# A change to a kernel

A Trainium2 kernel in Tile for eight cores. Each change is traced through the code before it is run; then its result is given, and at the end why.

## The inputs

From the reference program:

~~~python
D_MODEL = 1024
BATCH = 1
SEQ = 2048
DEPTH = 1
GRID_W = 64
CTX_LEN = 256
EPS = 1e-6
HGRN_HEADS = 4
HGRN_DK = 128
HGRN_DV = 128
HGRN_W = HGRN_HEADS * HGRN_DK
HGRN_VW = HGRN_HEADS * HGRN_DV
HGRN_CHUNK = 64
SGU_HEADS = 4
SGU_HEAD_DIM = 128
SGU_W = SGU_HEADS * SGU_HEAD_DIM
SGU_CHUNK = 128
ROWS_PER_CHUNK = SGU_CHUNK // GRID_W
MIX_W = HGRN_VW + SGU_W
IN_W = 3 * HGRN_W + 2 * HGRN_VW + 2 * SGU_W
SPLIT_POINTS = (HGRN_W, 2 * HGRN_W, 3 * HGRN_W, 3 * HGRN_W + HGRN_VW,
                3 * HGRN_W + 2 * HGRN_VW, 3 * HGRN_W + 2 * HGRN_VW + SGU_W)
N_GROUPS = 4
EXPERTS_PER_GROUP = 8
N_EXPERTS = N_GROUPS * EXPERTS_PER_GROUP
TOP_K = 2
D_EXPERT = 512
MOE_BLOCK = 128
kernel_name = 'hybrid_hgrn2_sgu_hmoe_dit'
_first_inputs = setup_float32
_narrow_inputs = setup_float32
~~~

The reference program's inputs, by name, type and shape, before any split over the cores:

~~~text
x: bfloat16 [1, 2048, 1024]
c: bfloat16 [1, 1024]
ctx: bfloat16 [1, 256, 1024]
c_ctx: bfloat16 [1024]
norm1: bfloat16 [1, 1024]
norm2: bfloat16 [1, 1024]
w_mod: bfloat16 [1, 1024, 6144]
b_mod: bfloat16 [1, 6144]
w_in: bfloat16 [1, 1024, 3584]
lb_logits: bfloat16 [1, 2, 512]
hgrn_norm: bfloat16 [1, 512]
sgu_norm: bfloat16 [1, 512]
sgu_w: bfloat16 [1, 4, 128, 128]
sgu_b: bfloat16 [1, 4, 128]
w_out: bfloat16 [1, 1024, 1024]
w_group: bfloat16 [1, 1024, 4]
b_group: bfloat16 [1, 4]
w_router: bfloat16 [1, 1024, 32]
b_router: bfloat16 [1, 32]
w_gate: bfloat16 [1, 32, 1024, 512]
w_up: bfloat16 [1, 32, 1024, 512]
w_down: bfloat16 [1, 32, 512, 1024]
final_norm: bfloat16 [1024]
~~~

## The kernel

This version passes the check below. Parts that the changes do not touch are left out, as marked.

~~~python
import numpy as np
import ml_dtypes
import concourse.bass as bass
import concourse.tile as tile
from concourse import mybir
from concourse.kernels.custom_comms.mesh import tile_mesh_allgather_device, tile_mesh_alltoall_device
BF = mybir.dt.bfloat16
F32 = mybir.dt.float32
I32 = mybir.dt.int32
U32 = mybir.dt.uint32
U16 = mybir.dt.uint16
ALU = mybir.AluOpType
ACT = mybir.ActivationFunctionType
RG = [list(range(8))]
EPS = 1e-6
ALL = ("core_a", "core_b", "hbm")
def input_shard_spec():
    return {
        "x": (None, ALL, None),
        "w_gate": (None, None, None, None),
    }
def _consts():
    n = 256
    t = np.arange(n)[:, None]
    i = np.arange(n)[None, :]
    ch_t, ch_i = t // 64, i // 64
    A = ((ch_t == ch_i) & (t <= i)).astype(np.float32) - ((ch_t == ch_i) & (t % 64 <= 31)).astype(np.float32)
    lim = np.where(ch_i < 3, 64 * (ch_i + 1) + 31, 255)
    KT = ((t > i) & (t <= lim)).astype(np.float32)
    r = [64 * m + 31 for m in range(4)]
    G = np.stack([(np.arange(n) <= r[m]) for m in range(4)], 1).astype(np.float32)
    tt = np.arange(n)
    D = np.stack([(tt > r[0]) & (tt <= r[1]), (tt > r[1]) & (tt <= r[2]), (tt > r[2]) & (tt <= r[3]),
                  (tt > r[3])][1:] + [np.ones(n, bool)], 1).astype(np.float32)
    flip2 = lambda m: m[::-1, ::-1]
    Ab, KTb = flip2(A), flip2(KT)
    Gb = G[::-1, ::-1]
    Db = D[::-1]
    cols = {}
    parts = []
    off = 0
    def add(name, a):
        nonlocal off
        a = np.asarray(a, np.float32)
        assert a.shape[0] == 128
        cols[name] = (off, a.shape[1])
        off += a.shape[1]
        parts.append(a)
    add("I", np.eye(128))
    add("AA0", np.concatenate([A[:128, :128], -A[:128, :128]], 1))
    add("AA1", np.concatenate([Ab[:128, :128], -Ab[:128, :128]], 1))
    for d, K in ((0, KT), (1, KTb)):
        for a in range(2):
            for b in range(2):
                if a != b and (a < b) == (d == 0):
                    continue
                add(f"KT{d}{a}{b}", K[a * 128:(a + 1) * 128, b * 128:(b + 1) * 128])
    for d, (g, dd) in ((0, (G, D)), (1, (Gb, Db))):
        z = np.concatenate([g, dd], 1)
        for a in range(2):
            add(f"C{d}{a}", z[a * 128:(a + 1) * 128])
    p = np.arange(128)
    add("LT", (p[:, None] < p[None, :]))
    add("GT", (p[:, None] > p[None, :]))
    add("ONE", np.ones((128, 128)))
    same = (p[:, None] // 64) == (p[None, :] // 64)
    add("M0", same & (p[:, None] <= p[None, :]))
    add("M1", same & (p[:, None] >= p[None, :]))
    add("IOTA", np.broadcast_to(p[None, :], (128, 128)))
    add("RT", np.broadcast_to(np.arange(16)[None, :, None], (128, 16, 16)).reshape(128, 256))
    add("GID", np.broadcast_to((np.arange(32) // 8)[None], (128, 32)))
    add("RST", np.broadcast_to((np.arange(64) % 16 != 0)[None], (128, 64)))
    add("GOFF", np.broadcast_to((np.arange(64) // 16 * 512)[None], (128, 64)))
    add("P", p[:, None])
    return cols, np.concatenate(parts, 1).astype(ml_dtypes.bfloat16)
def kernel(tc, ins, outs):
    nc = tc.nc
    cols, cnp = _consts()
    cdram = nc.inline_tensor(cnp, name="ctab")
    ptab = nc.inline_tensor((np.arange(128)[:, None] + np.array([0, 128])[None]).astype(np.int32), name="ptab")
    out = outs[0][0]
    pid = nc.sync.partition_id()
# ... lines 83 to 86 left out
    V, S, G_, T = nc.vector, nc.scalar, nc.gpsimd, nc.tensor
    H = nc.dram_tensor("h2_all", [2048, 1024], BF)
    YS = nc.dram_tensor("y_send", [2048, 1024], BF)
    YR = nc.dram_tensor("y_recv", [2048, 1024], BF)
    with tc.sbuf_pool(name="base", bufs=1) as base, tc.psum_pool(name="psum", bufs=8) as psp, \
            tc.sbuf_pool(name="wts", bufs=11) as wp:
        def ps(dt=F32):
            return psp.tile([128, 512 if dt == F32 else 1024], dt, name="bank", tag="bank")
        def chunk(k):
            return wp.tile([128, k, 4096 // k], BF, name="wchunk", tag="wchunk")
        cb = base.tile([128, cnp.shape[1]], BF, name="cb")
        def C(name, lo=0, n=None):
            o, w = cols[name]
            return cb[:, o + lo:o + (w if n is None else lo + n)]
        tc.keep_in_program_order(S.preload_act_table_set("exp_and_others"))
        SY = mybir.DependencyInfo(mybir.DependencyClass.Sync, mybir.DependencyReason.DATA)
        chain = []
        def ld(out, in_, w=3, after=None):
            d = nc.sync.dma_start(out=out, in_=in_)
            if len(chain) >= w:
                tc.add_manual_dep(d.ins, chain[-w].ins.name, SY, reason="pace")
            if after is not None:
                tc.add_manual_dep(d.ins, after.ins.name, SY, reason="after")
            chain.append(d)
            return d
        x_sb = base.tile([128, 2, 1024], BF, name="x_sb")
        ptb = base.tile([128, 2], I32, name="ptb")
        epst = base.tile([128, 1], F32, name="epst")
        V.memset(epst[:], EPS)
        small = lambda shape, dt, name: base.tile(shape, dt, name=name)
        from contextlib import ExitStack
        late_stack = ExitStack()
        with tc.sbuf_pool(name="pa", bufs=1) as pa:
            zs = ExitStack()
            pz = zs.enter_context(tc.sbuf_pool(name="pz", bufs=1))
            rows = pa.tile([128, 128], BF, name="rows")
            ctx_sb = pz.tile([128, 2, 1024], BF, name="ctx_sb")
            wma = wp.tile([128, 8, 256], BF, name="wma", tag="wchunk")
            wcx = pz.tile([128, 8, 320], BF, name="wcx")
# ... lines 126 to 142 left out
            vec = pa.tile([128, 96], F32, name="vec")
            V.tensor_copy(vec[:], rT[:, 0:96])
            sg = pa.tile([128, 16], F32, name="sg")
            S.activation(sg[:], vec[:, 0:16], ACT.Tanh, scale=0.5)
            sil = pa.tile([128, 2, 8], BF, name="sil")
            silt = pa.tile([128, 16], F32, name="silt")
# ... lines 149 to 151 left out
            mod = pa.tile([128, 2, 48], F32, name="mod")
            def modpart(nm, w, nj, b0):
# ... lines 154 to 158 left out
                mloc = pa.tile([128, 2 * nj], F32, name="mloc" + nm)
                V.tensor_copy(mloc[:], mps[:, 0:2 * nj])
                mall = pa.tile([128, 8, 2 * nj], F32, name="mall" + nm)
# ... lines 162 to 167 left out
            h1T = pa.tile([128, 8, 256], BF, name="h1T")
            hcT = pz.tile([128, 8, 256], BF, name="hcT")
            A1 = pa.tile([128, 2, 8], F32, name="A1")
# ... lines 171 to 174 left out
            W = {}
            def ldw(nm, src):
                W[nm] = chunk(8)
                for k in range(0, 8, 4):
                    ld(W[nm][:, k:k + 4], src[:, k:k + 4])
# ... lines 180 to 187 left out
            wsg = pa.tile([128, 4, 128], BF, name="wsg")
            ld(wsg[:], ins["sgu_w"][0].rearrange("h i j -> i h j"))
            bsg = pa.tile([128, 4, 128], BF, name="bsg")
            ld(bsg[:], ins["sgu_b"][0].partition_broadcast(128))
            wr = base.tile([128, 8, 36], BF, name="wr")
            ld(wr[:, :, 0:4], ins["w_group"][0].rearrange("(k p) f -> p k f", p=128))
            ld(wr[:, :, 4:36], ins["w_router"][0].rearrange("(k p) f -> p k f", p=128))
            brow = base.tile([1, 36], BF, name="brow")
            ld(brow[:, 0:4], ins["b_group"][:, :])
            ld(brow[:, 4:36], ins["b_router"][:, :])
            ld(ptb[:], ptab[:, :])
# ... lines 199 to 202 left out
            def rms(src, ncol, tag):
                ssq = pa.tile([128, 1], F32, name="ssq" + tag)
                junk = pa.tile([128, 1024], BF, name="junk", tag="junk", bufs=1)
                S.activation(junk[:, 0:ncol], src, ACT.Square, scale=ncol ** -0.5, accum_out=ssq[:])
                r = pa.tile([128, 1], F32, name="rst" + tag)
                S.activation(r[:], ssq[:], ACT.Ln, bias=epst[:])
                S.activation(r[:], r[:], ACT.Exp, scale=-0.5)
                return r
            for nm, src, dst, a in (("x", x_sb, h1T, 0), ("c", ctx_sb, hcT, 1)):
                xn = pz.tile([128, 2, 1024], BF, name="xn", tag="xn", bufs=2)
# ... lines 213 to 225 left out
            def log_gates(zps, lf, lk, n):
                ab = pz.tile([128, 512], F32, name="ab", tag="ab", bufs=2)
                S.activation(ab[:, 0:n], zps, ACT.Abs)
                ex = pz.tile([128, 512], F32, name="ex", tag="ex", bufs=2)
                S.activation(ex[:, 0:n], ab[:, 0:n], ACT.Exp, scale=-1.0)
                ln = pz.tile([128, 512], F32, name="ln", tag="ln", bufs=2)
                S.activation(ln[:, 0:n], ex[:, 0:n], ACT.Ln, bias=1.0)
                V.scalar_tensor_tensor(lf, zps, 0.0, ln[:, 0:n], ALU.min, ALU.subtract)
                V.tensor_tensor(lk, lf, zps, ALU.subtract)
            lf = pz.tile([128, 2, 2, 512], BF, name="lf")
            lk = pz.tile([128, 2, 2, 512], BF, name="lk")
# ... lines 237 to 243 left out
            vt = pa.tile([128, 2, 512], BF, name="vt")
            vz = pz.tile([128, 2, 4, 2, 128], BF, name="vz")
# ... lines 246 to 254 left out
            lfc = pz.tile([128, 2, 256], BF, name="lfc")
            lkc = pz.tile([128, 2, 256], BF, name="lkc")
            ic = pz.tile([128, 2, 64], BF, name="ic")
# ... lines 258 to 263 left out
            ktc = pz.tile([128, 2, 256], BF, name="ktc")
# ... lines 265 to 279 left out
            st = pz.tile([128, 2, 8, 64], F32, name="st")
# ... lines 281 to 290 left out
            gx = pa.tile([128, 2, 4, 8], F32, name="gx")
            S.activation(gx[:].rearrange("p a b c -> p (a b c)"), gp[:, 0:64], ACT.Exp)
            kt = pz.tile([128, 2, 2, 512], BF, name="kt")
# ... lines 294 to 301 left out
            spt = pa.tile([128, 2, 4, 3, 128], BF, name="spt")
            snd = pz.tile([128, 8, 2, 66], BF, name="snd")
# ... lines 304 to 321 left out
            rcv = pz.tile([128, 8, 2, 66], BF, name="rcv")
# ... lines 323 to 329 left out
            snd2 = pz.tile([128, 8, 2, 64], BF, name="snd2")
            V.tensor_copy(snd2[:].rearrange("p r d e -> p d r e"), st[:])
            rcv2 = pa.tile([128, 2, 8, 64], BF, name="rcv2")
            tile_mesh_alltoall_device(tc, rcv2[:], snd2[:], "R P S d e -> S P d R e", replica_groups=RG)
            qT = pa.tile([128, 4, 256], BF, name="qT")
# ... lines 335 to 342 left out
            E = pa.tile([128, 2, 4, 2, 2, 128], BF, name="E")
            qd = pa.tile([128, 2, 4, 256], BF, name="qd")
            qc = pa.tile([128, 2, 4, 256], BF, name="qc")
# ... lines 346 to 362 left out
            sc = pa.tile([128, 2, 2, 4, 128], BF, name="sc")
            zrow = pz.tile([1, 128], BF, name="zrow")
# ... lines 365 to 382 left out
            ls = ExitStack()
            pl = ls.enter_context(tc.sbuf_pool(name="pl", bufs=1, reuse_waits="tile"))
            pr = late_stack.enter_context(tc.sbuf_pool(name="pr", bufs=1, side="right", reuse_waits="tile"))
            zt = pl.tile([128, 1024], BF, name="zt")
            V.memset(zt[:], 0.0)
            nc.sync.dma_start(out=YS[:, :].rearrange("(a p) f -> p a f", p=128), in_=zt[:].unsqueeze(1).to_broadcast([128, 16, 1024]))
            x2 = pr.tile([128, 2, 1024], F32, name="x2")
            bc = pr.tile([128, 5, 1024], BF, name="bc")
            h2 = pr.tile([128, 2, 1024], BF, name="h2")
            wst = pl.tile([128, 4, 128], BF, name="wst")
# ... lines 393 to 396 left out
            vn = pl.tile([128, 2, 512], BF, name="vn")
            gv = pl.tile([128, 2, 512], BF, name="gv")
# ... lines 399 to 403 left out
            gu = pl.tile([128, 4, 256], BF, name="gu")
            sgl = pa.tile([128, 4, 256], BF, name="sgl")
            hgain = pa.tile([128, 4], F32, name="hgain")
            V.tensor_scalar(hgain[:], vec[:, 40:44], 0.5, None, ALU.mult)
            for nm in ("g", "u"):
                for h2_ in range(2):
# ... lines 410 to 417 left out
                    else:
                        th = pl.tile([128, 512], BF, name="th", tag="th", bufs=2)
                        S.activation(th[:], qp[:], ACT.Tanh, scale=0.5)
                        tg = pl.tile([128, 512], BF, name="tg", tag="tg", bufs=2)
# ... lines 422 to 426 left out
            mixT = pl.tile([128, 8, 256], BF, name="mixT")
            for t in range(2):
# ... lines 429 to 433 left out
                for h in range(4):
                    mx = pl.tile([128, 128], BF, name="mx", tag="mx", bufs=4)
# ... lines 436 to 438 left out
            for h in range(4):
# ... lines 440 to 453 left out
                o2 = pl.tile([128, 256], BF, name="o2", tag="o2", bufs=2)
# ... lines 455 to 457 left out
                rr = pl.tile([128, 256], BF, name="rro", tag="rro", bufs=2)
                lnv = pa.tile([128, 256], F32, name="lno", tag="lno", bufs=2)
                S.activation(lnv[:], msp[:, 0:256], ACT.Ln, bias=epst[:])
                S.activation(rr[:], lnv[:], ACT.Exp, scale=-0.5)
                t1 = pl.tile([128, 256], BF, name="t1o", tag="t1o", bufs=2)
# ... lines 463 to 465 left out
            bvec = pl.tile([128, 5, 8], BF, name="bvec")
# ... lines 467 to 478 left out
            for t in range(2):
# ... lines 480 to 487 left out
                hm = pl.tile([128, 1024], F32, name="hm", tag="hm", bufs=2)
# ... lines 489 to 491 left out
        for t in range(2):
            tile_mesh_allgather_device(tc, H[t * 1024:(t + 1) * 1024, :], h2[:, t], "R p f -> S (R p) f", replica_groups=RG)
        pidg = pid
        WE = []
        for e in range(4):
            g_ = chunk(8)
            u_ = chunk(8)
            d_ = chunk(4)
            ex = nc.sync.snap(pidg + 8 * e)
            for t_, nm in ((g_, "w_gate"), (u_, "w_up"), (d_, "w_down")):
                kk = t_.shape[1]
                src = ins[nm][0, bass.ds(ex, 1)].rearrange("e (k p) f -> p e k f", p=128)
                for hf in range(2):
                    sl = slice(hf * kk // 2, (hf + 1) * kk // 2)
                    ld(t_[:, sl].unsqueeze(1), src[:, :, sl])
            WE.append((g_, u_, d_))
        with tc.sbuf_pool(name="pb", bufs=1) as pb:
            h2T = pb.tile([128, 2, 8, 128], BF, name="h2T")
            snd3 = pb.tile([128, 8, 2, 4], BF, name="snd3")
            oidx = base.tile([128, 2, 2], U32, name="oidx")
            wgt = base.tile([128, 2, 2], F32, name="wgt")
            one1 = pb.tile([1, 128], BF, name="one1")
            V.memset(one1[:], 1.0)
            for t in range(2):
# ... lines 516 to 523 left out
                s_ = lambda shape, dt, nm: pb.tile(shape, dt, name=f"{nm}{t}")
# ... lines 525 to 533 left out
                d4 = s_([128, 4], F32, "d4")
                V.tensor_scalar(d4[:], lg[:, 0:4], gm[:, 0:1], None, ALU.subtract)
                e4 = s_([128, 4], F32, "e4")
                den = s_([128, 1], F32, "den")
                S.activation(e4[:], d4[:], ACT.Exp, accum_out=den[:])
                sel = s_([128, 32], F32, "sel")
                V.tensor_scalar(sel[:], C("GID"), gif[:], None, ALU.is_equal)
                neg = s_([128, 32], F32, "neg")
                V.tensor_scalar(neg[:], sel[:], 1.0, 1e30, ALU.subtract, ALU.mult)
# ... lines 543 to 548 left out
                dd = s_([128, 1], F32, "dd")
# ... lines 550 to 556 left out
                eif = s_([128, 2], F32, "eif")
                V.tensor_copy(eif[:], ei[:, 0:2])
                m1 = s_([128, 32], F32, "m1")
                V.tensor_scalar(m1[:], C("IOTA", 0, 32), eif[:, 0:1], None, ALU.is_equal)
                V.scalar_tensor_tensor(snd3[:, :, t, :].rearrange("p c g -> p g c"),
                                       C("IOTA", 0, 32).rearrange("p (g c) -> p g c", g=4), eif[:, 1:2],
                                       m1[:].rearrange("p (g c) -> p g c", g=4), ALU.is_equal, ALU.add)
                sh = s_([128, 2], U32, "sh")
                V.tensor_scalar(sh[:], ei[:, 0:2], 7, 8, ALU.bitwise_and, ALU.logical_shift_left)
                V.tensor_tensor(oidx[:, t], sh[:], ptb[:, t:t + 1].bitcast(U32).to_broadcast([128, 2]), ALU.bitwise_or)
            rcv3 = pb.tile([128, 8, 2, 4], BF, name="rcv3")
            f3 = lambda a: a.rearrange("p r t g -> p r (t g)")
            tile_mesh_alltoall_device(tc, f3(rcv3[:]), f3(snd3[:]), None, replica_groups=RG)
            Mg = pb.tile([128, 4, 2, 8], BF, name="Mg")
            V.tensor_copy(Mg[:].rearrange("p g t r -> p t r g"), rcv3[:].rearrange("p r t g -> p t r g"))
            mflat = Mg[:].rearrange("p g t r -> p (g t r)")
            rk = ps()
            T.matmul(rk[:, 0:64], C("LT"), mflat, start=True, stop=True)
            T.matmul(rk[:, 64:128], C("ONE"), mflat, start=True, stop=True)
            tot = pb.tile([128, 64], F32, name="tot")
            V.tensor_copy(tot[:], rk[:, 64:128])
            inc = pb.tile([128, 64], F32, name="inc")
            V.tensor_tensor_scan(inc[:], C("RST"), tot[:], 0.0, ALU.mult, ALU.add)
            po = pb.tile([128, 64], F32, name="po")
            V.tensor_tensor(po[:], inc[:], tot[:], ALU.subtract)
            V.tensor_tensor(po[:], po[:], C("GOFF"), ALU.add)
            V.tensor_tensor(po[:], po[:], rk[:, 0:64], ALU.add)
            V.tensor_scalar(po[:], po[:], 4096.0, None, ALU.add)
            V.tensor_tensor(po[:], po[:], mflat, ALU.mult)
            pos = pb.tile([128, 16], F32, name="pos")
            V.tensor_reduce(pos[:], po[:].rearrange("p (g r) -> p r g", g=4), mybir.AxisListType.X, ALU.add)
            posi = pb.tile([128, 16], I32, name="posi")
            V.tensor_scalar(posi[:], pos[:], -4096.0, None, ALU.add)
            loi = pb.tile([128, 16], I32, name="loi")
            V.tensor_scalar(loi[:], posi[:], 127, None, ALU.bitwise_and)
            hii = pb.tile([128, 16], I32, name="hii")
            V.tensor_scalar(hii[:], posi[:], 7, None, ALU.arith_shift_right)
            lob = pb.tile([128, 16], F32, name="lob")
            V.tensor_copy(lob[:], loi[:])
            hib = pb.tile([128, 16], BF, name="hib")
            V.tensor_copy(hib[:], hii[:])
            ohl = pb.tile([128, 16, 128], BF, name="ohl")
            for r in range(16):
                V.tensor_scalar(ohl[:, r], C("IOTA"), lob[:, r:r + 1], None, ALU.is_equal)
            ohh = pb.tile([128, 16, 3, 16], BF, name="ohh")
            V.tensor_tensor(ohh[:, :, 0], hib[:].unsqueeze(2).to_broadcast([128, 16, 16]),
                            C("IOTA", 0, 16).unsqueeze(1).to_broadcast([128, 16, 16]), ALU.is_equal)
            V.tensor_tensor(ohh[:, :, 1], ohh[:, :, 0], C("RT").rearrange("p (a b) -> p a b", a=16), ALU.mult)
            V.tensor_scalar(ohh[:, :, 2], ohh[:, :, 0], C("P"), None, ALU.mult)
            lst = ps()
            for r in range(16):
                T.matmul(lst[:, 0:48], ohl[:, r], ohh[:, r].rearrange("p a b -> p (a b)"), start=(r == 0), stop=(r == 15))
            lsb = pb.tile([128, 48], F32, name="lsb")
            V.tensor_copy(lsb[:], lst[:, 0:48])
            tk = pb.tile([128, 16], F32, name="tk")
            V.scalar_tensor_tensor(tk[:], lsb[:, 16:32], 128.0, lsb[:, 32:48], ALU.mult, ALU.add)
            emp = pb.tile([128, 16], F32, name="emp")
            V.tensor_scalar(emp[:], lsb[:, 0:16], -65536.0, 65536.0, ALU.mult, ALU.add)
            idx = pb.tile([128, 16], U32, name="idx")
            V.tensor_tensor(idx[:], tk[:], emp[:], ALU.add)
            xg = pb.tile([128, 16, 1024], BF, name="xg")
            G_.memset(xg[:].rearrange("p a b -> p (a b)"), 0.0)
            for b in range(16):
                G_.indirect_dma_start(out=xg[:, b], out_offset=None, in_=H[:, :],
                                      in_offset=bass.IndirectOffsetOnAxis(ap=idx[:, b:b + 1], axis=0),
                                      bounds_check=2047, oob_is_err=False)
            for e in range(4):
                wg_, wu_, wd_ = WE[e]
                xT = pb.tile([128, 8, 512], BF, name="xT", tag="xT", bufs=2)
                for b in range(4):
                    tp = ps(BF)
                    for k in range(8):
                        T.transpose(tp[:, k * 128:(k + 1) * 128], xg[:, e * 4 + b, k * 128:(k + 1) * 128], C("I"))
                    V.tensor_copy(xT[:, :, b * 128:(b + 1) * 128], tp[:].rearrange("p (k s) -> p k s", k=8))
                act = pb.tile([128, 4, 512], BF, name="act", tag="act", bufs=2)
                for f in range(4):
                    gp_, up_ = ps(), ps()
                    for k in range(8):
                        T.matmul(gp_[:], wg_[:, k, f * 128:(f + 1) * 128], xT[:, k], start=(k == 0), stop=(k == 7))
                    for k in range(8):
                        T.matmul(up_[:], wu_[:, k, f * 128:(f + 1) * 128], xT[:, k], start=(k == 0), stop=(k == 7))
                    sl_ = pb.tile([128, 512], BF, name="sl", tag="sl", bufs=2)
                    S.activation(sl_[:], gp_[:], ACT.Silu)
                    V.tensor_tensor(act[:, f], sl_[:], up_[:], ALU.mult)
                for b in range(4):
                    y = pb.tile([128, 1024], BF, name="y", tag="y", bufs=3)
                    for n in range(2):
                        yp = ps()
                        for f in range(4):
                            T.matmul(yp[:], act[:, f, b * 128:(b + 1) * 128], wd_[:, f, n * 512:(n + 1) * 512],
                                     start=(f == 0), stop=(f == 3))
                        if n == 0:
                            V.tensor_copy(y[:, 0:512], yp[:])
                        else:
                            S.copy(y[:, 512:1024], yp[:])
                    G_.indirect_dma_start(out=YS[:, :], out_offset=bass.IndirectOffsetOnAxis(ap=idx[:, e * 4 + b:e * 4 + b + 1], axis=0),
                                          in_=y[:], in_offset=None, bounds_check=2047, oob_is_err=False)
        tile_mesh_alltoall_device(tc, YR[:, :].rearrange("(r t p) f -> r t (p f)", r=8, t=2),
                                  YS[:, :].rearrange("(t s p) f -> t s (p f)", t=2, s=8), "R t S f -> S R t f", replica_groups=RG)
        tc.keep_in_program_order(S.preload_act_table_set("natural_log_exp_and_others"))
        with tc.sbuf_pool(name="pc", bufs=1) as pc:
            fin = pc.tile([128, 2, 1024], BF, name="fin")
            for t in range(2):
                ya = pc.tile([128, 2, 1024], BF, name=f"ya{t}")
                for j in range(2):
                    G_.indirect_dma_start(out=ya[:, j], out_offset=None, in_=YR[:, :],
                                          in_offset=bass.IndirectOffsetOnAxis(ap=oidx[:, t, j:j + 1], axis=0),
                                          bounds_check=2047, oob_is_err=False)
                f1 = pc.tile([128, 1024], BF, name=f"f1{t}")
                V.tensor_scalar(f1[:], ya[:, 0], wgt[:, t, 0:1], None, ALU.mult)
                f2 = pc.tile([128, 1024], BF, name=f"f2{t}")
                V.scalar_tensor_tensor(f2[:], ya[:, 1], wgt[:, t, 1:2], f1[:], ALU.mult, ALU.add)
                f3_ = pc.tile([128, 1024], BF, name=f"f3{t}")
                V.tensor_tensor(f3_[:], f2[:], bc[:, 3], ALU.mult)
                x3 = pc.tile([128, 1024], F32, name=f"x3{t}")
                V.tensor_tensor(x3[:], x2[:, t], f3_[:], ALU.add)
                ssq = pc.tile([128, 1], F32, name=f"fs{t}")
                jk = pc.tile([128, 1024], BF, name=f"jk{t}")
                S.activation(jk[:], x3[:], ACT.Square, scale=1 / 32, accum_out=ssq[:])
                rr = pc.tile([128, 1], F32, name=f"fr{t}")
# ... lines 677 to 679 left out
            every = pc.tile([128, 8, 2, 1024], BF, name="every")
# ... lines 681 to 683 left out
        late_stack.close()
~~~

## The check

Each version is built for the chip and then run in the instruction-level simulator with its race detector on. The run must end, and the outputs must be finite and agree with the reference within bounds. A version can fail by a data race, a semaphore race, a deadlock, NaN or inf, wrong values, a read of memory that it has not written, or a refusal by the build. The simulator fills memory that was never written with NaN and refuses most reads of bytes that still belong to an earlier tile. Tile gives a tile its slot at its first write; tiles of one tag take their slots in the order in which the code first writes them, while other ready work may be reordered; a deadlock over slots is found when the kernel is built.

## Change 1, to the kernel above

~~~diff
--- before.py
+++ after.py
@@ -13,6 +13,8 @@
 ACT = mybir.ActivationFunctionType
 RG = [list(range(8))]
 EPS = 1e-6
+CAP = 384
+NB = CAP // 128
 ALL = ("core_a", "core_b", "hbm")
 def input_shard_spec():
     return {
@@ -67,17 +69,19 @@
     add("M0", same & (p[:, None] <= p[None, :]))
     add("M1", same & (p[:, None] >= p[None, :]))
     add("IOTA", np.broadcast_to(p[None, :], (128, 128)))
-    add("RT", np.broadcast_to(np.arange(16)[None, :, None], (128, 16, 16)).reshape(128, 256))
+    tr = np.arange(16)
+    add("RTF", np.broadcast_to(tr[None], (128, 16)))
+    add("R8", np.broadcast_to((tr % 8)[None], (128, 16)))
     add("GID", np.broadcast_to((np.arange(32) // 8)[None], (128, 32)))
     add("RST", np.broadcast_to((np.arange(64) % 16 != 0)[None], (128, 64)))
-    add("GOFF", np.broadcast_to((np.arange(64) // 16 * 512)[None], (128, 64)))
+    add("GOFF", np.broadcast_to((np.arange(64) // 16 * CAP + 4096)[None], (128, 64)))
+    add("PG", np.broadcast_to((np.arange(32) // 4 + 8 * (np.arange(32) % 4))[None], (128, 32)))
     add("P", p[:, None])
     return cols, np.concatenate(parts, 1).astype(ml_dtypes.bfloat16)
 def kernel(tc, ins, outs):
     nc = tc.nc
     cols, cnp = _consts()
     cdram = nc.inline_tensor(cnp, name="ctab")
-    ptab = nc.inline_tensor((np.arange(128)[:, None] + np.array([0, 128])[None]).astype(np.int32), name="ptab")
     out = outs[0][0]
     pid = nc.sync.partition_id()
     x, ctx = ins["x"][0], ins["ctx"][0]
@@ -87,7 +91,6 @@
     V, S, G_, T = nc.vector, nc.scalar, nc.gpsimd, nc.tensor
     H = nc.dram_tensor("h2_all", [2048, 1024], BF)
     YS = nc.dram_tensor("y_send", [2048, 1024], BF)
-    YR = nc.dram_tensor("y_recv", [2048, 1024], BF)
     with tc.sbuf_pool(name="base", bufs=1) as base, tc.psum_pool(name="psum", bufs=8) as psp, \
             tc.sbuf_pool(name="wts", bufs=11) as wp:
         def ps(dt=F32):
@@ -110,7 +113,7 @@
             chain.append(d)
             return d
         x_sb = base.tile([128, 2, 1024], BF, name="x_sb")
-        ptb = base.tile([128, 2], I32, name="ptb")
+        pg = base.tile([128, 4], BF, name="pg")
         epst = base.tile([128, 1], F32, name="epst")
         V.memset(epst[:], EPS)
         small = lambda shape, dt, name: base.tile(shape, dt, name=name)
@@ -195,7 +198,7 @@
             brow = base.tile([1, 36], BF, name="brow")
             ld(brow[:, 0:4], ins["b_group"][:, :])
             ld(brow[:, 4:36], ins["b_router"][:, :])
-            ld(ptb[:], ptab[:, :])
+            ld(pg[:], cdram[:, bass.ds(cols["PG"][0] + pid * 4, 4)])
             wo = []
             for n in range(2):
                 ldw(f"wo{n}", w_out[:, :, n * 512:(n + 1) * 512])
@@ -383,9 +386,6 @@
             ls = ExitStack()
             pl = ls.enter_context(tc.sbuf_pool(name="pl", bufs=1, reuse_waits="tile"))
             pr = late_stack.enter_context(tc.sbuf_pool(name="pr", bufs=1, side="right", reuse_waits="tile"))
-            zt = pl.tile([128, 1024], BF, name="zt")
-            V.memset(zt[:], 0.0)
-            nc.sync.dma_start(out=YS[:, :].rearrange("(a p) f -> p a f", p=128), in_=zt[:].unsqueeze(1).to_broadcast([128, 16, 1024]))
             x2 = pr.tile([128, 2, 1024], F32, name="x2")
             bc = pr.tile([128, 5, 1024], BF, name="bc")
             h2 = pr.tile([128, 2, 1024], BF, name="h2")
@@ -489,27 +489,33 @@
                 V.scalar_tensor_tensor(hm[:], x2[:, t], r[:], bc[:, 1], ALU.mult, ALU.mult)
                 V.tensor_tensor(h2[:, t], hm[:], bc[:, 2], ALU.add)
             ls.close()
-        for t in range(2):
+        def gather_h(t):
             tile_mesh_allgather_device(tc, H[t * 1024:(t + 1) * 1024, :], h2[:, t], "R p f -> S (R p) f", replica_groups=RG)
-        pidg = pid
-        WE = []
-        for e in range(4):
-            g_ = chunk(8)
-            u_ = chunk(8)
-            d_ = chunk(4)
-            ex = nc.sync.snap(pidg + 8 * e)
-            for t_, nm in ((g_, "w_gate"), (u_, "w_up"), (d_, "w_down")):
-                kk = t_.shape[1]
-                src = ins[nm][0, bass.ds(ex, 1)].rearrange("e (k p) f -> p e k f", p=128)
-                for hf in range(2):
-                    sl = slice(hf * kk // 2, (hf + 1) * kk // 2)
-                    ld(t_[:, sl].unsqueeze(1), src[:, :, sl])
-            WE.append((g_, u_, d_))
+        gather_h(0)
         with tc.sbuf_pool(name="pb", bufs=1) as pb:
+            zt = pb.tile([128, 1024], BF, name="zt")
+            V.memset(zt[:], 0.0)
+            WE = []
+            for e in range(4):
+                g_ = chunk(8)
+                u_ = chunk(8)
+                d_ = chunk(4)
+                ex = nc.sync.snap(pid + 8 * e)
+                for t_, nm in ((g_, "w_gate"), (u_, "w_up"), (d_, "w_down")):
+                    kk = t_.shape[1]
+                    src = ins[nm][0, bass.ds(ex, 1)].rearrange("e (k p) f -> p e k f", p=128)
+                    for hf in range(2):
+                        sl = slice(hf * kk // 2, (hf + 1) * kk // 2)
+                        ld(t_[:, sl].unsqueeze(1), src[:, :, sl])
+                WE.append((g_, u_, d_))
+                if e == 1:
+                    for z in range(4):
+                        ld(YS[z * 512:(z + 1) * 512, :].rearrange("(a p) f -> p a f", p=128),
+                           zt[:].unsqueeze(1).to_broadcast([128, 4, 1024]))
             h2T = pb.tile([128, 2, 8, 128], BF, name="h2T")
-            snd3 = pb.tile([128, 8, 2, 4], BF, name="snd3")
-            oidx = base.tile([128, 2, 2], U32, name="oidx")
-            wgt = base.tile([128, 2, 2], F32, name="wgt")
+            idl = pb.tile([128, 2, 2, 2], BF, name="idl")
+            ocj = pb.tile([128, 2, 2, 8], BF, name="ocj")
+            wgt = pb.tile([128, 2, 2], F32, name="wgt")
             one1 = pb.tile([1, 128], BF, name="one1")
             V.memset(one1[:], 1.0)
             for t in range(2):
@@ -531,21 +537,23 @@
                 V.max_index(gi[:], gm[:], lg[:])
                 gif = s_([128, 1], F32, "gif")
                 V.tensor_copy(gif[:], gi[:, 0:1])
-                d4 = s_([128, 4], F32, "d4")
-                V.tensor_scalar(d4[:], lg[:, 0:4], gm[:, 0:1], None, ALU.subtract)
-                e4 = s_([128, 4], F32, "e4")
-                den = s_([128, 1], F32, "den")
-                S.activation(e4[:], d4[:], ACT.Exp, accum_out=den[:])
-                sel = s_([128, 32], F32, "sel")
-                V.tensor_scalar(sel[:], C("GID"), gif[:], None, ALU.is_equal)
                 neg = s_([128, 32], F32, "neg")
-                V.tensor_scalar(neg[:], sel[:], 1.0, 1e30, ALU.subtract, ALU.mult)
+                V.tensor_scalar(neg[:], C("GID"), gif[:], -1e30, ALU.not_equal, ALU.mult)
                 le = s_([128, 32], F32, "le")
                 V.tensor_tensor(le[:], neg[:], lp[:, 4:36], ALU.add)
                 em = s_([128, 8], F32, "em")
                 V.max(em[:], le[:])
                 ei = s_([128, 8], U32, "ei")
                 V.max_index(ei[:], em[:], le[:])
+                V.tensor_copy(idl[:, t, 0], ei[:, 0:2])
+                eib = s_([128, 2], U32, "eib")
+                V.tensor_scalar(eib[:], ei[:, 0:2], 7, None, ALU.bitwise_and)
+                V.tensor_copy(idl[:, t, 1], eib[:])
+                d4 = s_([128, 4], F32, "d4")
+                V.tensor_scalar(d4[:], lg[:, 0:4], gm[:, 0:1], None, ALU.subtract)
+                e4 = s_([128, 4], F32, "e4")
+                den = s_([128, 1], F32, "den")
+                S.activation(e4[:], d4[:], ACT.Exp, accum_out=den[:])
                 dd = s_([128, 1], F32, "dd")
                 V.tensor_tensor(dd[:], em[:, 1:2], em[:, 0:1], ALU.subtract)
                 ed = s_([128, 1], F32, "ed")
@@ -554,126 +562,178 @@
                 V.tensor_scalar(dn2[:], ed[:], 1.0, den[:], ALU.add, ALU.mult)
                 V.reciprocal(wgt[:, t, 0:1], dn2[:])
                 V.tensor_tensor(wgt[:, t, 1:2], wgt[:, t, 0:1], ed[:], ALU.mult)
-                eif = s_([128, 2], F32, "eif")
-                V.tensor_copy(eif[:], ei[:, 0:2])
-                m1 = s_([128, 32], F32, "m1")
-                V.tensor_scalar(m1[:], C("IOTA", 0, 32), eif[:, 0:1], None, ALU.is_equal)
-                V.scalar_tensor_tensor(snd3[:, :, t, :].rearrange("p c g -> p g c"),
-                                       C("IOTA", 0, 32).rearrange("p (g c) -> p g c", g=4), eif[:, 1:2],
-                                       m1[:].rearrange("p (g c) -> p g c", g=4), ALU.is_equal, ALU.add)
-                sh = s_([128, 2], U32, "sh")
-                V.tensor_scalar(sh[:], ei[:, 0:2], 7, 8, ALU.bitwise_and, ALU.logical_shift_left)
-                V.tensor_tensor(oidx[:, t], sh[:], ptb[:, t:t + 1].bitcast(U32).to_broadcast([128, 2]), ALU.bitwise_or)
-            rcv3 = pb.tile([128, 8, 2, 4], BF, name="rcv3")
-            f3 = lambda a: a.rearrange("p r t g -> p r (t g)")
-            tile_mesh_alltoall_device(tc, f3(rcv3[:]), f3(snd3[:]), None, replica_groups=RG)
-            Mg = pb.tile([128, 4, 2, 8], BF, name="Mg")
-            V.tensor_copy(Mg[:].rearrange("p g t r -> p t r g"), rcv3[:].rearrange("p r t g -> p t r g"))
-            mflat = Mg[:].rearrange("p g t r -> p (g t r)")
+            idr = pb.tile([128, 8, 8], BF, name="idr")
+            tile_mesh_allgather_device(tc, idr[:], idl[:].rearrange("p t k j -> p (t k j)"), "R p f -> S p R f", replica_groups=RG)
+            gather_h(1)
+            eq = pb.tile([128, 4, 2, 8, 2], BF, name="eq")
+            idv = idr[:].rearrange("p r (t k j) -> p k t r j", t=2, k=2)
+            for g in range(4):
+                V.tensor_scalar(eq[:, g], idv[:, 0], pg[:, g:g + 1], None, ALU.is_equal)
+            Mg = pb.tile([128, 4, 16], BF, name="Mg")
+            mflat = Mg[:].rearrange("p g r -> p (g r)")
+            eqv = eq[:].rearrange("p g t r j -> p (g t r) j")
+            V.tensor_tensor(mflat, eqv[:, :, 0], eqv[:, :, 1], ALU.add)
+            Ma = pb.tile([128, 16], BF, name="Ma")
+            V.tensor_tensor(eq[:, 0].rearrange("p t r j -> p (t r j)"), Mg[:, 0:2].rearrange("p g r -> p (g r)"),
+                            Mg[:, 2:4].rearrange("p g r -> p (g r)"), ALU.add)
+            e2v = eq[:, 0].rearrange("p t r j -> p (t r j)")
+            V.tensor_tensor(Ma[:], e2v[:, 0:16], e2v[:, 16:32], ALU.add)
             rk = ps()
-            T.matmul(rk[:, 0:64], C("LT"), mflat, start=True, stop=True)
-            T.matmul(rk[:, 64:128], C("ONE"), mflat, start=True, stop=True)
+            T.matmul(rk[:, 0:64], C("LT"), mflat, start=True, stop=True, skip_group_check=True)
+            T.matmul(rk[:, 64:128], C("ONE"), mflat, start=True, stop=True, skip_group_check=True)
+            T.matmul(rk[:, 128:144], C("LT"), Ma[:], start=True, stop=False, skip_group_check=True)
+            T.matmul(rk[:, 136:144], C("ONE"), Ma[:, 0:8], start=False, stop=True, skip_group_check=True)
             tot = pb.tile([128, 64], F32, name="tot")
             V.tensor_copy(tot[:], rk[:, 64:128])
             inc = pb.tile([128, 64], F32, name="inc")
             V.tensor_tensor_scan(inc[:], C("RST"), tot[:], 0.0, ALU.mult, ALU.add)
+            c4 = inc[:].rearrange("p (g r) -> p g r", g=4)[:, :, 15]
+            wid = pb.tile([128, 4 + 4 * (NB - 1)], I32, name="wid")
+            V.tensor_scalar(wid[:, 0:4], c4, 1.0, float(CAP), ALU.max, ALU.min)
+            wf = pb.tile([128, 4 * (NB - 1)], F32, name="wf")
+            for b in range(1, NB):
+                V.tensor_scalar(wf[:, 4 * b - 4:4 * b], c4, 128.0 * b, 511.0, ALU.is_gt, ALU.mult)
+            V.tensor_scalar(wid[:, 4:], wf[:], 1.0, None, ALU.add)
+            _, wv = nc.values_load_multi_w_load_instructions(
+                wid[0:1, :], engines=[mybir.EngineType.PE], min_val=1, max_val=512,
+                skip_runtime_bounds_check_because="clamped where they are computed")
+            regs = []
+            for i in range(4 * NB):
+                sr = T.shape_register(i)
+                tc.keep_in_program_order(T.move_shape([sr], [[(1, wv[i]), (1, 1), (1, 1), (1, 1)]]))
+                regs.append(sr)
             po = pb.tile([128, 64], F32, name="po")
             V.tensor_tensor(po[:], inc[:], tot[:], ALU.subtract)
+            V.tensor_tensor(po[:], po[:], rk[:, 0:64], ALU.add)
+            mv = pb.tile([128, 64], F32, name="mv")
+            V.scalar_tensor_tensor(mv[:], po[:], float(CAP), mflat, ALU.is_lt, ALU.mult)
             V.tensor_tensor(po[:], po[:], C("GOFF"), ALU.add)
-            V.tensor_tensor(po[:], po[:], rk[:, 0:64], ALU.add)
-            V.tensor_scalar(po[:], po[:], 4096.0, None, ALU.add)
-            V.tensor_tensor(po[:], po[:], mflat, ALU.mult)
+            V.tensor_tensor(po[:], po[:], mv[:], ALU.mult)
             pos = pb.tile([128, 16], F32, name="pos")
             V.tensor_reduce(pos[:], po[:].rearrange("p (g r) -> p r g", g=4), mybir.AxisListType.X, ALU.add)
             posi = pb.tile([128, 16], I32, name="posi")
             V.tensor_scalar(posi[:], pos[:], -4096.0, None, ALU.add)
-            loi = pb.tile([128, 16], I32, name="loi")
-            V.tensor_scalar(loi[:], posi[:], 127, None, ALU.bitwise_and)
-            hii = pb.tile([128, 16], I32, name="hii")
-            V.tensor_scalar(hii[:], posi[:], 7, None, ALU.arith_shift_right)
-            lob = pb.tile([128, 16], F32, name="lob")
+            loi = pb.tile([128, 2, 16], I32, name="loi")
+            V.tensor_scalar(loi[:, 0], posi[:], 127, None, ALU.bitwise_and)
+            V.tensor_scalar(loi[:, 1], posi[:], 7, None, ALU.arith_shift_right)
+            lob = pb.tile([128, 2, 16], F32, name="lob")
             V.tensor_copy(lob[:], loi[:])
-            hib = pb.tile([128, 16], BF, name="hib")
-            V.tensor_copy(hib[:], hii[:])
+            fld = pb.tile([128, 16, 5], F32, name="fld")
+            V.memset(fld[:], 1.0)
+            V.tensor_copy(fld[:, :, 1], C("RTF"))
+            V.tensor_scalar(fld[:, :, 2], fld[:, :, 2], C("P"), None, ALU.mult)
+            hp = pb.tile([128, 16], F32, name="hp")
+            V.tensor_scalar(hp[:], rk[:, 128:144], 128.0, None, ALU.is_ge)
+            V.scalar_tensor_tensor(fld[:, :, 3], hp[:], 8.0, C("R8"), ALU.mult, ALU.add)
+            V.scalar_tensor_tensor(fld[:, :, 4], hp[:], -128.0, rk[:, 128:144], ALU.mult, ALU.add)
             ohl = pb.tile([128, 16, 128], BF, name="ohl")
             for r in range(16):
-                V.tensor_scalar(ohl[:, r], C("IOTA"), lob[:, r:r + 1], None, ALU.is_equal)
-            ohh = pb.tile([128, 16, 3, 16], BF, name="ohh")
-            V.tensor_tensor(ohh[:, :, 0], hib[:].unsqueeze(2).to_broadcast([128, 16, 16]),
-                            C("IOTA", 0, 16).unsqueeze(1).to_broadcast([128, 16, 16]), ALU.is_equal)
-            V.tensor_tensor(ohh[:, :, 1], ohh[:, :, 0], C("RT").rearrange("p (a b) -> p a b", a=16), ALU.mult)
-            V.tensor_scalar(ohh[:, :, 2], ohh[:, :, 0], C("P"), None, ALU.mult)
+                V.tensor_scalar(ohl[:, r], C("IOTA"), lob[:, 0, r:r + 1], None, ALU.is_equal)
+            oh = pb.tile([128, 16, 4 * NB], F32, name="oh")
+            V.tensor_tensor(oh[:], lob[:, 1].unsqueeze(2).to_broadcast([128, 16, 4 * NB]),
+                            C("IOTA", 0, 4 * NB).unsqueeze(1).to_broadcast([128, 16, 4 * NB]), ALU.is_equal)
+            ohh = pb.tile([128, 16, 5, 4 * NB], BF, name="ohh")
+            V.tensor_tensor(ohh[:], oh[:].unsqueeze(2).to_broadcast([128, 16, 5, 4 * NB]),
+                            fld[:].unsqueeze(3).to_broadcast([128, 16, 5, 4 * NB]), ALU.mult)
             lst = ps()
+            nl = 5 * 4 * NB
             for r in range(16):
-                T.matmul(lst[:, 0:48], ohl[:, r], ohh[:, r].rearrange("p a b -> p (a b)"), start=(r == 0), stop=(r == 15))
-            lsb = pb.tile([128, 48], F32, name="lsb")
-            V.tensor_copy(lsb[:], lst[:, 0:48])
-            tk = pb.tile([128, 16], F32, name="tk")
-            V.scalar_tensor_tensor(tk[:], lsb[:, 16:32], 128.0, lsb[:, 32:48], ALU.mult, ALU.add)
-            emp = pb.tile([128, 16], F32, name="emp")
-            V.tensor_scalar(emp[:], lsb[:, 0:16], -65536.0, 65536.0, ALU.mult, ALU.add)
-            idx = pb.tile([128, 16], U32, name="idx")
-            V.tensor_tensor(idx[:], tk[:], emp[:], ALU.add)
-            xg = pb.tile([128, 16, 1024], BF, name="xg")
-            G_.memset(xg[:].rearrange("p a b -> p (a b)"), 0.0)
-            for b in range(16):
+                T.matmul(lst[:, 0:nl], ohl[:, r], ohh[:, r].rearrange("p a b -> p (a b)"), start=(r == 0), stop=(r == 15))
+            lsb = pb.tile([128, 5, 4 * NB], F32, name="lsb")
+            V.tensor_copy(lsb[:].rearrange("p a b -> p (a b)"), lst[:, 0:nl])
+            emp = pb.tile([128, 4 * NB], F32, name="emp")
+            V.tensor_scalar(emp[:], lsb[:, 0], -65536.0, 65536.0, ALU.mult, ALU.add)
+            tk = pb.tile([128, 2, 4 * NB], F32, name="tk")
+            for i in range(2):
+                V.scalar_tensor_tensor(tk[:, i], lsb[:, 1 + 2 * i], 128.0, lsb[:, 2 + 2 * i], ALU.mult, ALU.add)
+            idx = pb.tile([128, 2, 4 * NB], U32, name="idx")
+            V.tensor_tensor(idx[:], tk[:], emp[:].unsqueeze(1).to_broadcast([128, 2, 4 * NB]), ALU.add)
+            es = ExitStack()
+            pe = es.enter_context(tc.sbuf_pool(name="pe", bufs=1))
+            xg = pe.tile([128, 4 * NB, 1024], BF, name="xg")
+            for e in range(4):
+                (V if e % 2 else G_).memset(xg[:, e * NB:(e + 1) * NB].rearrange("p a b -> p (a b)"), 0.0)
+            for b in range(4 * NB):
                 G_.indirect_dma_start(out=xg[:, b], out_offset=None, in_=H[:, :],
-                                      in_offset=bass.IndirectOffsetOnAxis(ap=idx[:, b:b + 1], axis=0),
+                                      in_offset=bass.IndirectOffsetOnAxis(ap=idx[:, 0, b:b + 1], axis=0),
                                       bounds_check=2047, oob_is_err=False)
+            PT = pb.tile([128, 2, 8, 128], BF, name="PT")
+            wc = pb.tile([128, 2, 8], F32, name="wc")
+            mo = pb.tile([128, 2, 8], BF, name="mo")
+            oj = pe.tile([128, 2, 2, 8], F32, name="oj")
+            idlf = pb.tile([128, 2, 2], F32, name="idlf")
+            V.tensor_copy(idlf[:], idl[:, :, 1])
+            for t in range(2):
+                for j in range(2):
+                    V.tensor_scalar(oj[:, j, t], C("IOTA", 0, 8), idlf[:, t, j:j + 1], None, ALU.is_equal)
+                V.tensor_scalar(wc[:, t], oj[:, 0, t], wgt[:, t, 0:1], None, ALU.mult)
+                V.scalar_tensor_tensor(wc[:, t], oj[:, 1, t], wgt[:, t, 1:2], wc[:, t], ALU.mult, ALU.add)
+            V.tensor_tensor(mo[:], oj[:, 0], oj[:, 1], ALU.add)
+            rp = ps()
+            T.matmul(rp[:, 0:16], C("LT"), mo[:].rearrange("p t c -> p (t c)"), start=True, stop=False, skip_group_check=True)
+            T.matmul(rp[:, 8:16], C("ONE"), mo[:, 0], start=False, stop=True, skip_group_check=True)
+            rps = pb.tile([128, 16], F32, name="rps")
+            V.tensor_copy(rps[:], rp[:, 0:16])
+            Oh = pe.tile([128, 16, 128], BF, name="Oh")
+            for i in range(16):
+                V.tensor_scalar(Oh[:, i], C("IOTA"), rps[:, i:i + 1], wc[:, i // 8, i % 8:i % 8 + 1], ALU.is_equal, ALU.mult)
+            for t in range(2):
+                tp = ps(BF)
+                for c in range(8):
+                    T.transpose(tp[:, c * 128:(c + 1) * 128], Oh[:, t * 8 + c], C("I"))
+                S.copy(PT[:, t].rearrange("p a b -> p (a b)"), tp[:])
             for e in range(4):
                 wg_, wu_, wd_ = WE[e]
-                xT = pb.tile([128, 8, 512], BF, name="xT", tag="xT", bufs=2)
-                for b in range(4):
+                xT = pe.tile([128, 8, CAP], BF, name="xT", tag="xT", bufs=2)
+                for b in range(NB):
                     tp = ps(BF)
                     for k in range(8):
-                        T.transpose(tp[:, k * 128:(k + 1) * 128], xg[:, e * 4 + b, k * 128:(k + 1) * 128], C("I"))
-                    V.tensor_copy(xT[:, :, b * 128:(b + 1) * 128], tp[:].rearrange("p (k s) -> p k s", k=8))
-                act = pb.tile([128, 4, 512], BF, name="act", tag="act", bufs=2)
+                        T.transpose(tp[:, k * 128:(k + 1) * 128], xg[:, e * NB + b, k * 128:(k + 1) * 128], C("I"))
+                    (S.copy if b % 2 else V.tensor_copy)(xT[:, :, b * 128:(b + 1) * 128], tp[:].rearrange("p (k s) -> p k s", k=8))
+                act = pe.tile([128, 4, CAP], BF, name="act", tag="act", bufs=2)
                 for f in range(4):
                     gp_, up_ = ps(), ps()
-                    for k in range(8):
-                        T.matmul(gp_[:], wg_[:, k, f * 128:(f + 1) * 128], xT[:, k], start=(k == 0), stop=(k == 7))
-                    for k in range(8):
-                        T.matmul(up_[:], wu_[:, k, f * 128:(f + 1) * 128], xT[:, k], start=(k == 0), stop=(k == 7))
-                    sl_ = pb.tile([128, 512], BF, name="sl", tag="sl", bufs=2)
-                    S.activation(sl_[:], gp_[:], ACT.Silu)
-                    V.tensor_tensor(act[:, f], sl_[:], up_[:], ALU.mult)
-                for b in range(4):
-                    y = pb.tile([128, 1024], BF, name="y", tag="y", bufs=3)
+                    for o_, w_ in ((gp_, wg_), (up_, wu_)):
+                        for k in range(8):
+                            T.matmul(o_[:, 0:CAP].shape_from_register(regs[e]), w_[:, k, f * 128:(f + 1) * 128],
+                                     xT[:, k].shape_from_register(regs[e]), start=(k == 0), stop=(k == 7))
+                    sl_ = pe.tile([128, CAP], BF, name="sl", tag="sl", bufs=2)
+                    S.activation(sl_[:], gp_[:, 0:CAP], ACT.Silu)
+                    V.tensor_tensor(act[:, f], sl_[:], up_[:, 0:CAP], ALU.mult)
+                for b in range(NB):
+                    y = pe.tile([128, 1024], BF, name="y", tag="y", bufs=3)
                     for n in range(2):
                         yp = ps()
                         for f in range(4):
-                            T.matmul(yp[:], act[:, f, b * 128:(b + 1) * 128], wd_[:, f, n * 512:(n + 1) * 512],
-                                     start=(f == 0), stop=(f == 3))
-                        if n == 0:
-                            V.tensor_copy(y[:, 0:512], yp[:])
-                        else:
-                            S.copy(y[:, 512:1024], yp[:])
-                    G_.indirect_dma_start(out=YS[:, :], out_offset=bass.IndirectOffsetOnAxis(ap=idx[:, e * 4 + b:e * 4 + b + 1], axis=0),
+                            rhs = wd_[:, f, n * 512:(n + 1) * 512]
+                            o_ = yp[:]
+                            if b:
+                                rhs = rhs.shape_from_register(regs[4 * b + e])
+                                o_ = o_.shape_from_register(regs[4 * b + e])
+                            T.matmul(o_, act[:, f, b * 128:(b + 1) * 128], rhs, start=(f == 0), stop=(f == 3))
+                        (V.tensor_copy if n == 0 else S.copy)(y[:, n * 512:(n + 1) * 512], yp[:])
+                    G_.indirect_dma_start(out=YS[:, :], out_offset=bass.IndirectOffsetOnAxis(ap=idx[:, 1, e * NB + b:e * NB + b + 1], axis=0),
                                           in_=y[:], in_offset=None, bounds_check=2047, oob_is_err=False)
-        tile_mesh_alltoall_device(tc, YR[:, :].rearrange("(r t p) f -> r t (p f)", r=8, t=2),
-                                  YS[:, :].rearrange("(t s p) f -> t s (p f)", t=2, s=8), "R t S f -> S R t f", replica_groups=RG)
-        tc.keep_in_program_order(S.preload_act_table_set("natural_log_exp_and_others"))
-        with tc.sbuf_pool(name="pc", bufs=1) as pc:
+            tc.keep_in_program_order(S.preload_act_table_set("natural_log_exp_and_others"))
+            es.close()
+            pc = es.enter_context(tc.sbuf_pool(name="pc", bufs=1, reuse_waits="tile"))
+            yr = pc.tile([128, 8, 1024], BF, name="yr")
+            tile_mesh_alltoall_device(tc, yr[:], YS[0:1024, :].rearrange("(s p) f -> p s f", p=128), "R P S f -> S P R f",
+                                      replica_groups=RG)
             fin = pc.tile([128, 2, 1024], BF, name="fin")
             for t in range(2):
-                ya = pc.tile([128, 2, 1024], BF, name=f"ya{t}")
-                for j in range(2):
-                    G_.indirect_dma_start(out=ya[:, j], out_offset=None, in_=YR[:, :],
-                                          in_offset=bass.IndirectOffsetOnAxis(ap=oidx[:, t, j:j + 1], axis=0),
-                                          bounds_check=2047, oob_is_err=False)
-                f1 = pc.tile([128, 1024], BF, name=f"f1{t}")
-                V.tensor_scalar(f1[:], ya[:, 0], wgt[:, t, 0:1], None, ALU.mult)
-                f2 = pc.tile([128, 1024], BF, name=f"f2{t}")
-                V.scalar_tensor_tensor(f2[:], ya[:, 1], wgt[:, t, 1:2], f1[:], ALU.mult, ALU.add)
-                f3_ = pc.tile([128, 1024], BF, name=f"f3{t}")
-                V.tensor_tensor(f3_[:], f2[:], bc[:, 3], ALU.mult)
                 x3 = pc.tile([128, 1024], F32, name=f"x3{t}")
-                V.tensor_tensor(x3[:], x2[:, t], f3_[:], ALU.add)
-                ssq = pc.tile([128, 1], F32, name=f"fs{t}")
-                jk = pc.tile([128, 1024], BF, name=f"jk{t}")
+                for n in range(2):
+                    ns = slice(n * 512, n * 512 + 512)
+                    cp = ps()
+                    for c in range(8):
+                        T.matmul(cp[:], PT[:, t, c], yr[:, c, ns], start=(c == 0), stop=(c == 7))
+                    V.tensor_tensor(x3[:, ns], cp[:], bc[:, 3, ns], ALU.mult)
+                    V.tensor_tensor(x3[:, ns], x3[:, ns], x2[:, t, ns], ALU.add)
+                ssq = pb.tile([128, 1], F32, name=f"fs{t}")
+                jk = pc.tile([128, 1024], BF, name="jk", tag="jk", bufs=1)
                 S.activation(jk[:], x3[:], ACT.Square, scale=1 / 32, accum_out=ssq[:])
-                rr = pc.tile([128, 1], F32, name=f"fr{t}")
+                rr = pb.tile([128, 1], F32, name=f"fr{t}")
                 S.activation(rr[:], ssq[:], ACT.Ln, bias=epst[:])
                 S.activation(rr[:], rr[:], ACT.Exp, scale=-0.5)
                 V.scalar_tensor_tensor(fin[:, t], x3[:], rr[:], bc[:, 4], ALU.mult, ALU.mult)
@@ -681,4 +741,5 @@
             tile_mesh_allgather_device(tc, every[:].rearrange("p r t f -> p r (t f)"), fin[:].rearrange("p t f -> p (t f)"),
                                        "R p f -> S p R f", replica_groups=RG)
             nc.sync.dma_start(out=out.rearrange("(r t p) f -> p r t f", r=8, t=2), in_=every[:])
+            es.close()
         late_stack.close()
~~~

### Trace

1. The diff, hunk by hunk.
 - Constants: `CAP = 384`, `NB = 3`. `RT` becomes `RTF` and `R8`, `GOFF` uses stride 384 plus 4096, `PG` is new, `ptab` goes.
 - `YR` goes. `ptb` becomes `pg` [128,4], loaded from `cdram` by `pid`.
 - The `zt` zeroing of `YS` moves into `pb`, as four `ld` calls after expert 1's weights.
 - `gather_h(0)` stays early; `gather_h(1)` moves behind a new allgather of expert ids (`idl` to `idr`).
 - Routing: `neg` in one instruction; `idl` replaces `snd3` and `oidx`.
 - Ranks: `eq`, `Mg`, `Ma`, two more matmuls in bank `rk`, counts into `wid`, twelve PE values and shape registers.
 - Lists: five fields per slot; `idx` [128,2,12].
 - `xg` shrinks to 12 blocks in pool `pe`; `PT` is a weighted one-hot.
 - Expert loop: matmul widths from registers; the PSUM evacuations stay at fixed width.
 - End: `yr` in SBUF by all-to-all, combine by matmul in `cp`, `pc` opened after `pe` closes.

2. Constants. Does bf16 hold `GOFF`? The values are 4096, 4480, 4864 and 5248. The bf16 spacing there is 32, and they are 128, 140, 152 and 164 times 32, so they are exact. `PG` column 4c+g holds c+8g, and the load at `cols["PG"][0] + pid * 4` gives `pid + 8g`, the same experts that `ex = nc.sync.snap(pid + 8 * e)` loads.

3. Are ids written before they are sent? `V.tensor_copy(idl[:, t, 0], ei[:, 0:2])` and `V.tensor_copy(idl[:, t, 1], eib[:])` fill all eight values for t = 0, 1. `idr` takes f = (t k j), and `idv` splits it in that order. `eq[:, g]` is [t, r, j], so `Mg` is (g, t·8+r). A token's two experts differ and lie in one group of eight, so their values modulo 8 differ; a token meets a given core once and `Ma` is 0 or 1.

4. PSUM bank `rk`. Could a later start destroy an open sum? Columns 0:64 and 64:128 are complete single matmuls. `rk[:, 128:144]` starts third; the zero region is the whole bank, but only bits are cleared, as the Trainium skill's PSUM page states. The fourth, `rk[:, 136:144]` with start False, meets bits set by the third and adds. Column 128+8+r is then the rank of second-half tokens behind all first-half ones. TensorE's matmuls complete in program order, so this closes.

5. Positions, by hand. For expert 2 the offset is 768+4096. A token at rank 5 gives 4869, minus 4096 is 773: low part 5, block 6 = 2·3+0, matching `idx[:, 0, e * NB + b]`. A token without a local expert gives -4096: low part 0, block -32, no match in `IOTA` 0..11. `fld` 1 and 2 give (t·8+r)·128+p, the row of `H` as `gather_h` lays it out. `fld` 3 and 4 give row r·128+rank of `YS`, or 1024 up when the rank reaches 128, which is not sent. Empty slots give 65536, out of `bounds_check`. Whether any destination exceeds 128 or any expert 384 depends on the data; balanced means are 64 and 128.

6. Widths. `wid[:, 0:4]` is the count clamped to 1..384; for b = 1, 2 the entry is 512 if the count exceeds 128b, otherwise 1. Index 4b+e in `regs[4 * b + e]` agrees with the layout. Twelve values and twelve shape registers on PE: the Trainium skill does not say how many exist.

7. Space. Left and right fixed: `wts` 90112, `cb` 2433 columns = 4866, `x_sb` 4096, `pr` 22528, small base tiles about 750: about 122400 bytes. `pb` adds about 22300 (`ohl`, `h2T`, `PT` 4096 each, `zt` 2048, `ohh` 1920, `oh` 768, rest small). `pe` is 24576+128+4096+12288+6144+1536+6144 = 54912. `pc` is 16384+4096+8192+2048+32768 = 63488. The larger total is about 208200 bytes against about 212800, which fits by about 4600 as far as printed tiles show.

8. Weights and slots. Twelve chunks go through eleven `wchunk` slots; the order g, u, d per expert is unchanged. The last `d_` can reuse a slot after its earlier reader. The `YS` zeroing follows expert 1's loads, so it does not stand behind that twelfth load. No cycle appears. The scatter into `YS` touches the same DRAM tensor, so it is ordered behind the zeroing by Tile's access tracking.

9. The expert loop: who writes the bytes that the evacuation reads? The matmul is `T.matmul(o_[:, 0:CAP].shape_from_register(regs[e]), ...)`. Its moving operand and output have n columns, n = count. Take e = 0 with count 130: each of the eight k trips writes columns 0..129 of `gp_`. Nothing else writes `gp_`. Then `S.activation(sl_[:], gp_[:, 0:CAP], ACT.Silu)` reads columns 0..383, so 130..383 were not written by this tile. `V.tensor_tensor(act[:, f], sl_[:], up_[:, 0:CAP], ALU.mult)` does the same on `up_`.

10. What do those columns hold? `ps()` rotates eight slots of tag `bank`, and the banks have served earlier tiles, such as the bf16 transposes `tp`. The columns are bytes of an earlier tile. Could `start=True` cover them? The PSUM page says first_mm clears bits, not data, and unwritten bytes keep old data. So it does not.

11. Would the values be harmless? Column s of `act` feeds only output row s of `yp`, and rows past the count have index 65536, so the scatter drops them. The numbers reaching `YS` would be right. The check nevertheless refuses the read itself, before any masking.

12. The second such place. For b = 1 with count 100, the width is 1: `o_` covers column 0 of `yp`, yet `y[:, n * 512:(n + 1) * 512]` is copied from all 512 columns. The same holds there, 511 columns unwritten. It comes after step 9's read.

13. Is it avoidable on some data? Step 9 needs only one expert count below 384. There are 4096 assignments over 32 experts; counts all at 384 would need 12288. So some core always has the short write, on any schedule.

14. The end, briefly. `Oh` is token by slot with weight; its transpose `PT` is slot by token, and `T.matmul(cp[:], PT[:, t, c], yr[:, c, ns], ...)` sums over c. Ranks `rps` repeat step 4's formula on the local tokens. `yr[p, s]` is filled by the all-to-all from 1024 zeroed-then-scattered rows. `cp` is fully written at 512 columns. The operands are legal: one PSUM input per Vector instruction.

15. Weighing. Routing, ranks, lists and combine hold on the printed lines. Data-dependent overflow of 128 or 384 is possible, as is a builder refusal over registers, but neither is shown. The fixed-width read of `gp_` after a register-width write is certain on every schedule, and it precedes the scatter. The forecast is a refused read of PSUM bytes that still belong to an earlier tile; if the simulator let such bytes through, the dropped rows would leave the result right.

Verdict before the run: it reads memory that it has not written, or goes out of bounds (chance of passing: 30 in 100).

### Result

The version read memory that it had not written, or went out of bounds.

~~~text
concourse.bass_interp.WorkerFailure: Worker process crashed during simulation: 1 (exit code 1), 2 (exit code 1), 3 (exit code 1), 4 (exit code 1), 5 (exit code 1), 6 (exit code 1), 7 (exit code 1), 8 (exit code 1)
Worker 1 raised RuntimeError: Attempt to read data for psum tensor bank_1686 (id: 89) accessed memory that's potentially conflicting with
- bank_1154 (line 97, id: 73)
- bank_1406 (line 97, id: 81)
(The other workers' errors are in thi
~~~

## Trying a fix

Steps 9 and 10 found it. Worker 1's refused tile is `bank_1686` (id 89); `bank_1154` (73) and `bank_1406` (81) lie eight ids apart, matching eight rotating slots. Likely these are the first `gp_`, `rk` and its predecessor. The message is cut afterwards. Step 12's `yp` needs the same cure.

~~~diff
--- before.py
+++ after.py
@@ -695,4 +695,5 @@
                     gp_, up_ = ps(), ps()
                     for o_, w_ in ((gp_, wg_), (up_, wu_)):
+                        V.memset(o_[:, 0:CAP], 0.0)
                         for k in range(8):
                             T.matmul(o_[:, 0:CAP].shape_from_register(regs[e]), w_[:, k, f * 128:(f + 1) * 128],
@@ -705,4 +706,6 @@
                     for n in range(2):
                         yp = ps()
+                        if b:
+                            V.memset(yp[:], 0.0)
                         for f in range(4):
                             rhs = wd_[:, f, n * 512:(n + 1) * 512]
~~~

Each memset writes every column that is read later, and the matmul with `start=True` overwrites its leading columns. The rest stays zero and reaches only rows that the scatter drops. No tile or byte is added; the first write of these banks moves to Vector, behind each slot's earlier readers, so no cycle appears. The remaining risks are a capacity of 128 or 384 exceeded by the data, and a fault behind this read in the combine or the reused pools. Chance of passing: 77 in 100.

The patched version passed the check.

The pass confirms that defining the columns in front of the short matmuls closes the refused read; that `bank_1686` was `gp_` stays unconfirmed, and no run tested the `yp` memset alone. The patch cures the fault and keeps the register widths. It adds 48 Vector memsets, and the first matmul into each such bank now waits for one. It was not run on a chip.

## Why change 1 failed

The rule comes from the check's text: most reads of bytes that still belong to an earlier tile are refused, the evacuation reads here among them, so every column they read must first be written by the tile's own writers. Before the change, `T.matmul(gp_[:], ...)`, its twin on `up_` and the one on `yp` wrote all 512 columns, exactly what was read.

On a chip. The stale columns are likely harmless: column s of `act` feeds only row s, and rows past the count have an index that `bounds_check=2047` drops. Rows of a skipped block are dropped too. The PSUM page says unwritten bytes keep old data.

The trace in hindsight. Step 9 decided it, with step 10 for the earlier tile's bytes; step 12's second place has the same defect, and the patched version fills both. Step 13 holds too. Step 7's 22300 for `pb` is an estimate, since part of the per-`t` tiles is left out, and the step limits itself to the printed tiles. One detail of step 5 is false: when the rank reaches 128 the row lies 896 above r·128+rank, not 1024, because `fld` 4 takes 128 off the rank; it is still past the 1024 rows that are sent. Step 6 left the number of shape registers open; the patched version builds and passes with twelve on the PE, which settles it for this kernel. Step 5's capacity doubt is settled for the tested inputs only, since the patched version keeps 128 and 384.

To carry over. When a matmul's output width moves into a register, check that every read of that PSUM tile stays within that width, or that the tile's own writers fill the columns beyond it before the read, and likewise for any fixed-width buffer that receives the result.
